# A change to a kernel

A Trainium2 kernel in raw Bass. Each change is traced through the code before it is run; then its result is given, and at the end why.

## The inputs

From the reference program:

~~~python
D_MODEL = 1024
BATCH = 1
SEQ = 2048
DEPTH = 1
CHUNK = 64
EPS = 1e-6
GLA_HEADS = 4
GLA_DK = 64
GLA_DV = 128
GLA_LOWRANK = 16
GLA_GATE_NORM = 16.0
GLA_QK = GLA_HEADS * GLA_DK
GLA_V = GLA_HEADS * GLA_DV
SWA_HEADS = 8
SWA_KV_HEADS = 2
SWA_HD = 64
SWA_WINDOW = 128
SWA_WIN_CHUNKS = max(1, SWA_WINDOW // CHUNK)
SWA_Q = SWA_HEADS * SWA_HD
SWA_KV = SWA_KV_HEADS * SWA_HD
MIX_WIDTH = GLA_V + SWA_Q
IN_SPLITS = (GLA_QK, GLA_QK, GLA_V, GLA_V, GLA_LOWRANK, SWA_Q, SWA_KV, SWA_KV)
IN_WIDTH = 2 * GLA_QK + 2 * GLA_V + GLA_LOWRANK + SWA_Q + 2 * SWA_KV
N_GROUPS = 4
EXP_PER_GROUP = 8
N_EXPERTS = N_GROUPS * EXP_PER_GROUP
TOP_K = 2
D_FF_EXPERT = 512
MOE_BLOCK = 256
kernel_name = "hymba_gla_swa_sink_hmoe_block"
_drawn_inputs = setup_inputs
def setup_inputs(seed: int = 0) -> dict:
    key = jax.random.key(seed)
    ks = jax.random.split(key, 20)
    f32 = jnp.float32
    L, D = DEPTH, D_MODEL
    nrm = lambda k, shape, s: jax.random.normal(k, shape, f32) * s
    return {
        "x": jax.random.normal(ks[0], (BATCH, SEQ, D), f32),
        "norm1_w": 1.0 + nrm(ks[1], (L, D), 0.02),
        "w_in": nrm(ks[2], (L, D, IN_WIDTH), D ** -0.5),
        "b_in": nrm(ks[3], (L, IN_WIDTH), 0.01),
        "gla_w_a2": nrm(ks[4], (L, GLA_LOWRANK, GLA_QK), GLA_LOWRANK ** -0.5),
        "gla_b_a2": nrm(ks[5], (L, GLA_QK), 0.1),
        "gla_norm_w": 1.0 + nrm(ks[6], (L, GLA_DV), 0.02),
        "swa_sinks": nrm(ks[7], (L, SWA_HEADS), 0.5),
        "w_out": nrm(ks[8], (L, MIX_WIDTH, D), MIX_WIDTH ** -0.5),
        "norm2_w": 1.0 + nrm(ks[9], (L, D), 0.02),
        "w_group": nrm(ks[10], (L, D, N_GROUPS), D ** -0.5),
        "b_group": nrm(ks[11], (L, N_GROUPS), 0.01),
        "w_router": nrm(ks[12], (L, D, N_EXPERTS), D ** -0.5),
        "b_router": nrm(ks[13], (L, N_EXPERTS), 0.01),
        "w_gate": nrm(ks[14], (L, N_EXPERTS, D, D_FF_EXPERT), D ** -0.5),
        "w_up": nrm(ks[15], (L, N_EXPERTS, D, D_FF_EXPERT), D ** -0.5),
        "w_down": nrm(ks[16], (L, N_EXPERTS, D_FF_EXPERT, D), D_FF_EXPERT ** -0.5),
        "final_norm_w": 1.0 + nrm(ks[17], (D,), 0.02),
    }
def setup_inputs(seed=0):
    import zlib
    import numpy as np
    out = dict(_drawn_inputs(seed))
    spreads = {}
    factors = {'b_in': 2.802,
     'gla_norm_w': 3.571,
     'swa_sinks': 27.568,
     'b_group': 18.276,
     'b_router': 4.728,
     'final_norm_w': 8.285,
     'norm2_w': 3.578}
    for name, (base, spread) in spreads.items():
        noise = np.random.default_rng([zlib.crc32(name.encode()), seed]).standard_normal(out[name].shape)
        drawn = base * np.exp(spread * noise) if base else spread * noise
        out[name] = __import__('jax').numpy.asarray(drawn.astype(out[name].dtype))
    for name, factor in factors.items():
        out[name] = (out[name] * factor).astype(out[name].dtype)
    return out
~~~

## The kernel

This version passes the check below. Parts that the changes do not touch are left out, as marked.

~~~python
from contextlib import ExitStack
import concourse.bass as bass
import numpy as np
from concourse import mybir
F32 = mybir.dt.float32
BF16 = mybir.dt.bfloat16
I32 = mybir.dt.int32
ALU = mybir.AluOpType
ACT = mybir.ActivationFunctionType
AX = mybir.AxisListType
P = 128
SEQ, D = 2048, 1024
NT = SEQ // P
KD = D // P
CHUNK = 64
EPS = 1e-6
HA, DK, DV, LOWRANK = 4, 64, 128, 16
HB, HD = 8, 64
WK = P + CHUNK
QKA, VA = HA * DK, HA * DV
NEG = -1.0e30
C_QK, C_V, C_G, C_LR, C_QB = 0, 2 * QKA, 2 * QKA + VA, 2 * QKA + 2 * VA, 2 * QKA + 2 * VA + LOWRANK
C_KB = C_QB + HB * HD
C_VB = C_KB + 2 * HD
IN_W = C_VB + 2 * HD
S_QB, S_KB, S_VB, S_LR = C_LR, C_LR + HB * HD, C_LR + HB * HD + 2 * HD, IN_W - LOWRANK
NG, EPG = 4, 8
NE = NG * EPG
NR = NG + NE
FF = 512
KF = FF // P
CAP = 256
MAIN = 160
NOV = 25
NSLOT = (NE + NOV) * CAP
TAIL = 32
SPARE = 2 * P
WIDTHS = (P, P + TAIL // 2, MAIN)
def wait(eng, sem, n):
    if not (isinstance(n, int) and n <= 0):
        eng.wait_ge(sem, n)
def wait_apart(eng, rider, *waits):
    waits = [(sem, n if isinstance(n, int) else eng.compute_val(n)) for sem, n in waits
             if not (isinstance(n, int) and n <= 0)]
    eng.wait_ge(*rider)
    for sem, n in waits:
        eng.wait_ge(sem, n)
CREDIT = 16
class Semaphores:
    def __init__(self, nc, ctx):
        self.made, self.nc, self.ctx = {}, nc, ctx
    def __call__(self, name):
        if name not in self.made:
            self.made[name] = self.ctx.enter_context(self.nc.semaphore(name))
        return self.made[name]
JOBS = [
# ... lines 57 to 62 left out
    ("pTp", 1, {"pT_ready": (3, 1)}), ("pTc0", 1, {"pT_ready": (3, 2)}),
    ("pTc1", 1, {"pT_ready": (3, 3)}), ("g", 0, {"g_ready": (1, 1)}),
    ("og0", 1, {"og_taken": (2, 1)}), ("og1", 1, {"og_taken": (2, 2)}),
    ("ob0", 1, {"ob_taken": (2, 1)}), ("ob1", 1, {"ob_taken": (2, 2)}),
    ("kv", 0, {"kblr_taken": (1, 1), "vb_ready": (1, 1)}), ("mixAT", 1, {"mixAT_taken": (1, 1)}),
    ("la", 0, {"ls_ready": (1, 1)}), ("qb", 0, {"qbT_ready": (1, 1)}),
    ("xTa", -1, {"uT_ready": (2, 1)}), ("xTb", -1, {"uT_ready": (2, 2)}),
    ("wo0", 1, {"h_ready": (2, 1)}), ("wo1", 1, {"h_ready": (2, 2)}),
    ("s0", 0, {"s_taken": (4, 1)}), ("s1", 0, {"s_taken": (4, 2)}),
    ("s2", 0, {"s_taken": (4, 3)}), ("s3", 0, {"s_taken": (4, 4)}),
    ("bb", 0, {"decays_ready": (1, 1)}), ("bl", 0, {"dec_ready": (1, 1)}),
]
INDEX = {name: k for k, (name, _, _) in enumerate(JOBS)}
def mixer(nc, sem, bank, A, C, scratch, ctx):
    def sb(name, shape, dt=F32):
        return ctx.enter_context(nc.sbuf_tensor(name, shape, dt))
# ... lines 79 to 82 left out
    norm1 = sb("norm1_sb", [P, KD])
# ... lines 84 to 89 left out
    cums = sb("cums", [P, 2, P])
    cind = sb("cind", [P, 2])
    causal = sb("causal", [P, P], I32)
    neghalf = sb("neghalf", [P, HA])
    x = sb("x_sb", [P, D])
    h = sb("h_sb", [P, 2, D])
    xn = sb("xn", [P, D])
    v2 = sb("v2_sb", [P, D])
    junk = sb("junk", [P, D], BF16)
    uT = sb("uT", [P, KD, P])
    u2T = sb("u2T", [P, KD, P])
    ss = sb("ss", [P, 16])
    qk = sb("qk_sb", [P, 2 * QKA])
    v = sb("v_sb", [P, 2, VA])
    g = sb("g_sb", [P, VA])
    gm = sb("gm", [P, VA])
    lrT = sb("lrT", [LOWRANK + 1, P])
    la_t = sb("la_t", [P, QKA])
    g_t = sb("g_t", [P, VA])
    ls = sb("ls_sb", [P, QKA])
    E = sb("decays", [P, 3, QKA])
    dec = sb("dec", [P, 4])
    qd = sb("qd", [P, QKA])
    ki = sb("ki", [P, QKA])
    ke = sb("ke", [P, QKA])
    qdkiT = sb("qdkiT", [P, 4, P])
    attm = sb("attm", [P, HA, P])
    S = sb("S", [P, 2, 2, DV])
# ... lines 118 to 129 left out
    nought = sb("nought", [P, 128])
    ident, norm2, logits = C["ident"], C["norm2"], C["logits"]
    m_, nm, sums, esink, den, rden = (sm[:, n, :] for n in range(6))
    b_tm_vb = b_tm[:, C_LR:C_LR + 2 * HD + LOWRANK]
    def loads(sp):
        sp.dma_start(x[:, :], A["x"][0:P, :]).then_inc(sem("x_loaded"), 16)
        for lo, hi in ((0, C_V), (C_V, C_G), (C_G, C_LR), (C_LR, IN_W)):
            for dst, src, end in ((S_KB, C_KB, IN_W), (S_LR, C_LR, C_QB), (S_QB, C_QB, C_KB)) if lo == C_LR else ((lo, lo, hi),):
                sp.dma_start(w_in[:, :, dst:dst + end - src], A["w_in"][0, :, src:end].rearrange("(k p) n -> p k n", p=P))\
                    .then_inc(sem("w_qb_loaded" if src == C_QB else f"w_in_loaded{lo}"), 16)
            if lo == C_QK:
                sp.dma_start(b_tm[:, 0:C_V], A["b_in"][0:1, 0:C_V].to_broadcast([P, C_V])).then_inc(sem("b_qk_loaded"), 16)
            if lo == C_V:
                sp.wait_ge(sem("xn_ready"), 1)
                sp.dma_start(x[:, :], A["x"][P:2 * P, :]).then_inc(sem("x_loaded"), 16)
            if lo == C_G:
                for dst, src in [(b_tm[:, C_V:C_LR], A["b_in"][0:1, C_V:C_LR].to_broadcast([P, C_LR - C_V])),
                                 (b_tm_vb[:, 0:2 * HD], A["b_in"][0:1, C_VB:IN_W].to_broadcast([P, 2 * HD])),
                                 (b_tm_vb[:, 2 * HD:], A["b_in"][0:1, C_LR:C_QB].to_broadcast([P, LOWRANK])),
                                 (b_fm[:, :], A["b_fm"]), (w_a2[:, :], A["w_a2"])]:
                    sp.dma_start(dst, src).then_inc(sem("consts"), 16)
        for dst, src in [(sinks[:, :], A["swa_sinks"].to_broadcast([P, HB])),
                         (gnorm[:, :], A["gla_norm_w"].to_broadcast([P, DV])),
                         (cums[:, :, :], A["c_cums"]), (cind[:, :], A["c_cind"]),
                         (causal[:, :], A["c_causal"]),
                         (alibi[:, :, :], A["c_alibi"])]:
            sp.dma_start(dst, src).then_inc(sem("late_consts"), 16)
        sp.dma_start(w_out[:, 0:HA, :], A["w_out"][0, 0:VA, :].rearrange("(k p) n -> p k n", p=P)).then_inc(sem("w_out_loaded"), 16)
        for gg in range(2):
            rows = A["w_out"][0, VA + gg * 4 * HD:VA + (gg + 1) * 4 * HD, :]
            sp.dma_start(w_out[gg * HD:(gg + 1) * HD, HA:KD, :], rows.rearrange("(c p) n -> p c n", p=HD)).then_inc(sem("w_out_loaded"), 16)
        sp.dma_start(w_r[:, :, 0:NG], A["w_group"][0].rearrange("(k p) n -> p k n", p=P)).then_inc(sem("w_out_loaded"), 16)
        sp.dma_start(w_r[:, :, NG:NR], A["w_router"][0].rearrange("(k p) n -> p k n", p=P)).then_inc(sem("w_out_loaded"), 16)
        sp.dma_start(b_r[:, 0:NG], A["b_group"].to_broadcast([P, NG])).then_inc(sem("w_out_loaded"), 16)
        sp.dma_start(b_r[:, NG:NR], A["b_router"].to_broadcast([P, NE])).then_inc(sem("w_out_loaded"), 16)
    def act_loads(act):
        first = [(neghalf[:, :], A["c_neghalf"]), (ident, A["c_ident"]), (norm1[:, :], A["norm1_t"]),
                 (norm2, A["norm2_t"]), (C["tie"][:, :], A["c_tie"])]
        for dst, src in first:
            act.dma_start(dst, src).then_inc(sem("first_consts"), 16)
    def clear_spare(sp):
        spare = scratch["h"][SEQ:SEQ + SPARE, :].rearrange("(b p) (r c) -> b p r c", p=P, c=128)
        src = nought[:, None, :].to_broadcast([P, D // 128, 128])
        for b in range(SPARE // P):
            sp.dma_start(spare[b], src).then_inc(sem("spare_cleared"), 16)
    FIRST, CONSTS, LATE, W_OUT = 5 * 16, 5 * 16, 6 * 16, 7 * 16
    rider = (sem("first_consts"), FIRST)
    def tile_rows(ap, t):
        return ap[t * P:(t + 1) * P, :] if isinstance(t, int) else ap[bass.ds(t * P, P), :]
    def sp_iter(sp, i, par):
        if not isinstance(i, int) or 1 <= i < NT - 1:
            wait_apart(sp, rider, (sem("xn_ready"), i + 1))
            nxt = i + 1 if isinstance(i, int) else (i + 1) & (NT - 1)
            sp.dma_start(x[:, :], tile_rows(A["x"], nxt)).then_inc(sem("x_loaded"), 16)
        if not isinstance(i, int) or i < NT:
            if isinstance(i, int) and i == 1:
                clear_spare(sp)
            wait_apart(sp, rider, (sem("h_stored"), 16 * (i - 1)),
                       (sem("v2_ready"), i - 1))
            sp.dma_start(h[:, par, :], tile_rows(A["x"], i)).then_inc(sem("xr_loaded"), 16)
        if not isinstance(i, int) or 1 <= i <= NT:
            wait_apart(sp, rider, (sem("h_ready"), 2 * i))
            sp.dma_start(tile_rows(scratch["h"], i - 1), h[:, 1 - par, :]).then_inc(sem("h_stored"), 16)
            wait_apart(sp, rider, (sem("v2_ready"), i))
            sp.dma_start(tile_rows(scratch["v2"], i - 1), v2[:, :]).then_inc(sem("v2_stored"), 16)
    def runs(k, i):
        lag = JOBS[k][1]
        return not isinstance(i, int) or 0 <= i - lag < NT + (lag < 0)
    def bank_free(k, i):
        j, it = k, i
        for _ in range(12):
            j -= 8
            if j < 0:
                j, it = j + len(JOBS), it - 1
            if isinstance(it, int) and it < -1:
                return []
            if runs(j, it):
                name, lag, taken = JOBS[j]
                return [(sem(s), (it - lag) * per + nth) for s, (per, nth) in taken.items()]
        return []
    def pe_iter(pe, i, par):
        bk = {name: bank[k % 8] for k, (name, _, _) in enumerate(JOBS)}
        def on(name):
            k = INDEX[name]
            if not runs(k, i):
                return False
            for s, n in bank_free(k, i):
                wait(pe, s, n)
            return True
        def transposes(name, src, n):
            for c in range(n):
                m = pe.transpose(bk[name][:, c * P:(c + 1) * P], src(c), ident)
            m.then_inc(sem(name + "_done"), 1)
        def project(name, lo, hi, col=0, stop_inc=True):
            for k in range(KD):
                m = pe.matmul(bk[name][:, col:col + hi - lo], uT[:, k, :], w_in[:, k, lo:hi],
                              start=k == 0, stop=k == KD - 1)
            return m
        def project_T(name, lo, hi, col):
            for k in range(KD):
                m = pe.matmul(bk[name][0:hi - lo, col:col + P], w_in[:, k, lo:hi], uT[:, k, :],
                              start=k == 0, stop=k == KD - 1)
            return m
        def transpose_x(t):
            wait(pe, sem("xn_ready"), t + 1)
            transposes("xTa", lambda c: xn[:, c * P:(c + 1) * P], 4)
            if not (isinstance(t, int) and t == 0):
                on("xTb")
            transposes("xTb", lambda c: xn[:, (4 + c) * P:(5 + c) * P], 4)
        def wo(n, chunks):
            if chunks[0] == HA:
                if not on(f"wo{n}"):
                    return
                if isinstance(i, int) and i == 1 and n == 0:
                    wait(pe, sem("w_out_loaded"), W_OUT)
                wait(pe, sem("ob_taken"), 2 * i)
            elif not runs(INDEX["wo0"], i):
                return
            for k in chunks:
                if k == 0:
                    wait(pe, sem("mixAT_taken"), i)
                m = pe.matmul(bk[f"wo{n}"][:, :], mixT[:, k, :], w_out[:, k, n * 512:(n + 1) * 512],
                              start=k == HA, stop=k == HA - 1)
            if k == HA - 1:
                m.then_inc(sem("wo_done"), 1)
        if isinstance(i, int) and i == 0:
            transpose_x(0)
        if on("qk"):
            if isinstance(i, int) and i == 0:
                wait(pe, sem(f"w_in_loaded{C_QK}"), 16)
            wait(pe, sem("uT_ready"), 2 * i + 2)
            project("qk", C_QK, C_V).then_inc(sem("qk_done"), 1)
        if on("qdki"):
# ... lines 263 to 282 left out
        if runs(INDEX["dS0"], i):
            wait_apart(pe, rider, *bank_free(INDEX["dS0"], i), *bank_free(INDEX["dS1"], i), (sem("ke_ready"), i))
            for hh in range(HA):
                a, pr = hh % 2, hh // 2
# ... lines 287 to 361 left out
        if on("qb"):
            if isinstance(i, int) and i == 0:
                wait(pe, sem("w_qb_loaded"), 16)
            for m_ in range(4):
                m = project_T("qb", S_QB + m_ * P, S_QB + (m_ + 1) * P, m_ * P)
                if m_ == 0:
                    on("la")
                    wait(pe, sem("vb_ready"), i + 1)
                    pe.transpose(bk["la"][0:LOWRANK, QKA:QKA + P], vb[:, par, 2 * HD:], ident).then_inc(sem("lrT_done"), 1)
                if m_ == 2:
                    wait(pe, sem("lrT_ready"), i + 1)
                    pe.matmul(bk["la"][:, 0:QKA], lrT[:, :], w_a2[:, :], start=True, stop=True).then_inc(sem("la_done"), 1)
            m.then_inc(sem("qb_done"), 1)
        if (not isinstance(i, int) or i + 1 < NT) and on("xTa"):
            transpose_x(i + 1)
# ... lines 377 to 389 left out
        if on("bb"):
            wait(pe, sem("ls_ready"), i + 1)
            if isinstance(i, int) and i == 0:
                wait(pe, sem("late_consts"), LATE)
# ... lines 394 to 396 left out
        if on("bl"):
            for pr in range(2):
                m = pe.matmul(bk["bl"][:, 2 * pr:2 * pr + 2], ls[:, pr * P:(pr + 1) * P], cind[:, :],
                              start=True, stop=True)
            m.then_inc(sem("bl_done"), 1)
    BK = {name: bank[k % 8] for k, (name, _, _) in enumerate(JOBS)}
    def act_iter(act, i, par):
        old = not isinstance(i, int) or 1 <= i <= NT
        new = not isinstance(i, int) or i < NT
        def square(t):
            wait(act, sem("x_loaded"), 16 * (t + 1))
            wait(act, sem("ss2_ready"), t - 2)
            act.activation(junk[:, :], x[:, :], ACT.Square, accum_out=ss[:, 0:1]).then_inc(sem("ss1_ready"), 1)
        if isinstance(i, int) and i == 0:
            square(0)
        if old:
# ... lines 413 to 416 left out
            for n, (name, dst) in enumerate((("pTp", pTp[:, :, :]), ("pTc0", pTc[:, 0:4, :]), ("pTc1", pTc[:, 4:8, :]))):
                wait(act, sem(name + "_done"), i)
                wait(act, sem("ob_done"), 2 * (i - 1))
                act.activation(dst.rearrange("p a b -> p (a b)"), BK[name][:, :], ACT.Copy).then_inc(sem("pT_ready"), 1)
        if not isinstance(i, int) or i + 1 < NT:
            wait(act, sem("rstd1_ready"), i + 1)
            square(i + 1)
        if old:
            for a in range(2):
                wait(act, sem("og_done"), 2 * (i - 1) + a + 1)
                if a == 0:
                    wait(act, sem("ss1_ready"), min(i + 2, NT) if isinstance(i, int) else i + 2)
                for pr in range(2):
                    hh = 2 * pr + a
# ... lines 431 to 451 left out
                .then_inc(sem("mixAT_taken"), 1)
        if new:
            wait(act, sem("lrT_done"), i + 1)
            wait(act, sem("la_done"), i)
            act.activation(lrT[0:LOWRANK, :], BK["la"][0:LOWRANK, QKA:QKA + P], ACT.Copy).then_inc(sem("lrT_ready"), 1)
            wait(act, sem("la_done"), i + 1)
            wait(act, sem("ls_ready"), i)
            act.activation(la_t[:, :], BK["la"][:, 0:QKA], ACT.Abs).then_inc(sem("la_abs"), 1)
            act.wait_ge(sem("la_abs"), 2 * i + 1)
            act.activation(la_t[:, :], la_t[:, :], ACT.Exp, scale=-1.0).then_inc(sem("la_abs"), 1)
            act.wait_ge(sem("la_abs"), 2 * i + 2)
            act.activation(la_t[:, :], la_t[:, :], ACT.Ln, bias=1.0).then_inc(sem("la_ln"), 1)
            wait(act, sem("qb_done"), i + 1)
            for n in range(4):
                m = act.activation(qbT[:, n, :], BK["qb"][:, n * P:(n + 1) * P], ACT.Identity, bias=b_fm[:, n:n + 1])
# ... lines 467 to 474 left out
        if old:
            wait(act, sem("h_ready"), 2 * i)
            wait(act, sem("ssg_ready"), 2 * i)
            act.activation(junk[:, :], h[:, 1 - par, :], ACT.Square, accum_out=ss[:, 8:9]).then_inc(sem("ss2_ready"), 1)
        if new:
            wait(act, sem("lsg_ready"), i + 1)
# ... lines 481 to 483 left out
            act.activation(E[:, 0:2, :].rearrange("p a b -> p (a b)"), BK["bb"][:, :], ACT.Exp)
            act.activation(E[:, 2, :], BK["bb"][:, 0:QKA], ACT.Exp, scale=-1.0).then_inc(sem("decays_ready"), 1)
            wait(act, sem("bl_done"), i + 1)
            wait(act, sem("S_ready"), i)
            act.activation(dec[:, :], BK["bl"][:, 0:4], ACT.Exp).then_inc(sem("dec_ready"), 1)
            wait(act, sem("nm_ready"), i + 1)
            for hh in range(HB):
                act.activation(sc[:, hh, :], sc[:, hh, :], ACT.Exp, bias=nm[:, hh:hh + 1], accum_out=sums[:, hh:hh + 1])
            act.activation(esink, esink, ACT.Exp).then_inc(sem("exps_ready"), 1)
    def dve_iter(v_, i, par):
        old = not isinstance(i, int) or 1 <= i <= NT
        new = not isinstance(i, int) or i < NT
        old2 = not isinstance(i, int) or 2 <= i
        dve = nc.vector
        def normalise_x(t):
            wait(v_, sem("rstd1_ready"), t + 1)
            if not isinstance(t, int) or t >= 1:
                wait(v_, sem("xTb_done"), t)
            dve.tensor_scalar(xn[:, :], x[:, :], ss[:, 1:2], None, ALU.mult).then_inc(sem("xn_ready"), 1)
        def spread_x(t):
            for n, name in enumerate(("xTa", "xTb")):
                wait(v_, sem(name + "_done"), t + 1)
                wait(v_, sem("qb_done"), t)
                dve.tensor_tensor(uT[:, 4 * n:4 * n + 4, :], BK[name][:, :].rearrange("p (a b) -> p a b", a=4),
                                  norm1[:, 4 * n:4 * n + 4].unsqueeze(2).to_broadcast([P, 4, P]), ALU.mult)\
                    .then_inc(sem("uT_ready"), 1)
        if isinstance(i, int) and i == 0:
            dve.memset(nought[:, :], 0.0).then_inc(sem("filled"), 1)
            dve.memset(lrT[:, :], 1.0).then_inc(sem("filled"), 1)
            dve.memset(attm[:, :, :], 0.0).then_inc(sem("filled"), 1)
            dve.memset(S[:, 0, :, :], 0.0).then_inc(sem("filled"), 1)
            dve.memset(kb[:, :, 0:CHUNK], 0.0).then_inc(sem("filled"), 1)
            wait(v_, sem("first_consts"), FIRST)
            normalise_x(0)
            spread_x(0)
        if old:
# ... lines 520 to 522 left out
            dve.scalar_tensor_tensor(qd[:, :], qk[:, 0:QKA], DK ** -0.5, E[:, 0, :], ALU.mult, ALU.mult)
            dve.tensor_tensor(ki[:, :], qk[:, QKA:], E[:, 2, :], ALU.mult).then_inc(sem("qdki_ready"), 1)
            dve.tensor_tensor(ke[:, :], qk[:, QKA:], E[:, 1, :], ALU.mult).then_inc(sem("ke_ready"), 1)
            wait(v_, sem("exps_ready"), i)
            dve.tensor_tensor(den, sums, esink, ALU.add).then_inc(sem("den_steps"), 1)
# ... lines 528 to 534 left out
        if new:
# ... lines 536 to 540 left out
            wait(v_, sem("qk_done"), i + 1)
            dve.tensor_tensor(qk[:, :], BK["qk"][:, :], b_tm[:, C_QK:C_V], ALU.add).then_inc(sem("qk_ready"), 1)
        if old2:
            for n, name in enumerate(("u2Ta", "u2Tb")):
                wait(v_, sem(name + "_done"), i - 1)
                wait(v_, sem("router_done"), i - 2)
                dve.tensor_tensor(u2T[:, 4 * n:4 * n + 4, :], BK[name][:, :].rearrange("p (a b) -> p a b", a=4),
                                  norm2[:, 4 * n:4 * n + 4].unsqueeze(2).to_broadcast([P, 4, P]), ALU.mult)\
                    .then_inc(sem("u2T_ready"), 1)
        if old:
            for a in range(2):
                if isinstance(i, int) and i == 1:
                    wait(v_, sem("filled"), 5)
                wait_apart(v_, rider, (sem("og_done"), 2 * (i - 1)),
                           (sem("att_done"), 2 * (i - 1) + a + 1))
                dve.copy_predicated(attm[:, a::2, :], causal[:, None, :].to_broadcast([P, 2, P]),
# ... lines 557 to 570 left out
        if new:
            wait(v_, sem("v_done"), i + 1)
            if isinstance(i, int) and i == 0:
                wait(v_, sem("consts"), CONSTS)
            dve.tensor_tensor(v[:, par, :], BK["v"][:, :], b_tm[:, C_V:C_G], ALU.add).then_inc(sem("v_ready"), 1)
            if not isinstance(i, int) or i + 1 < NT:
                normalise_x(i + 1)
        if old2:
            wait(v_, sem("router_done"), i - 1)
            t = i - 2
            dst = logits[:, t, :] if isinstance(t, int) else logits[:, bass.ds(t, 1), :].rearrange("p o n -> p (o n)")
            dve.tensor_tensor(dst, BK["router"][:, 0:NR], b_r[:, :], ALU.add).then_inc(sem("logits_ready"), 1)
        if new:
            wait(v_, sem("g_done"), i + 1)
            wait(v_, sem("gm_ready"), i)
            dve.tensor_tensor(g[:, :], BK["g"][:, :], b_tm[:, C_G:C_LR], ALU.add).then_inc(sem("g_ready"), 1)
        if old:
            wait(v_, sem("rstdg_ready"), i)
# ... lines 589 to 597 left out
        if new:
            wait(v_, sem("kblr_taken"), i + 1)
            wait(v_, sem("ob_done"), 2 * i)
            dve.tensor_tensor(vb[:, par, :], BK["kv"][:, P:2 * P + LOWRANK], b_tm_vb, ALU.add).then_inc(sem("vb_ready"), 1)
            if not isinstance(i, int) or i >= 1:
                dve.tensor_copy(vlo[:, :], vb[64:128, 1 - par, 0:2 * HD]).then_inc(sem("vlo_ready"), 1)
            wait(v_, sem("kb_halves"), i + 1)
            dve.tensor_copy(kb[64:128, 0, CHUNK:], kb[0:64, 0, CHUNK:])
            dve.tensor_copy(kb[0:64, 1, CHUNK:], kb[64:128, 1, CHUNK:]).then_inc(sem("kb_ready"), 1)
            wait(v_, sem("la_ln"), i + 1)
            wait(v_, sem("bl_done"), i)
            dve.scalar_tensor_tensor(ls[:, :], BK["la"][:, 0:QKA], 0.0, la_t[:, :], ALU.min, ALU.subtract)\
                .then_inc(sem("ls_ready"), 1)
            if not isinstance(i, int) or i + 1 < NT:
                spread_x(i + 1)
        if old:
            wait(v_, sem("xr_loaded"), 16 * i)
            for n in range(2):
                wait(v_, sem("wo_done"), 2 * (i - 1) + n + 1)
                hs = h[:, 1 - par, n * 512:(n + 1) * 512]
                dve.tensor_tensor(hs, BK[f"wo{n}"][:, :], hs, ALU.add).then_inc(sem("h_ready"), 1)
        if new:
            wait(v_, sem("g_ln"), i + 1)
# ... lines 621 to 623 left out
                wait(v_, sem("late_consts"), LATE)
# ... lines 625 to 639 left out
        if old:
            wait(v_, sem("rstd2_ready"), i)
            wait(v_, sem("v2_stored"), 16 * (i - 1))
            wait(v_, sem("u2Tb_done"), i - 1)
            dve.tensor_scalar(v2[:, :], h[:, 1 - par, :], ss[:, 9:10], None, ALU.mult).then_inc(sem("v2_ready"), 1)
    def pool_iter(po, i, par):
        old = not isinstance(i, int) or 1 <= i <= NT
        new = not isinstance(i, int) or i < NT
        pool = nc.gpsimd
        def rstd(ready, done, step, n_ready, n_done, src, dst, width, count, *also):
            wait_apart(po, rider, (sem(ready), n_ready), *also)
            pool.tensor_scalar(src, src, 1.0 / count, EPS, ALU.mult, ALU.add).then_inc(sem(step), 1)
            wait(po, sem(step), n_done)
            pool.tensor_tensor(dst, src, neghalf[:, 0:width], ALU.pow).then_inc(sem(done), 1)
        def rstd_x(t):
            rstd("ss1_ready", "rstd1_ready", "mean1", t + 1, t + 1, ss[:, 0:1], ss[:, 1:2], 1, D,
                 (sem("xn_ready"), t))
        if isinstance(i, int) and i == 0:
            rstd_x(0)
        if not isinstance(i, int) or i + 1 < NT:
            rstd_x(i + 1)
        if old:
            rstd("ssg_ready", "rstdg_ready", "meang", 2 * i, i, ss[:, 4:8], ss[:, 12:16], HA, DV,
# ... lines 663 to 667 left out
                wait(po, sem("late_consts"), LATE)
# ... lines 669 to 675 left out
def pipeline(eng, step):
    step(eng, 0, 0)
    step(eng, 1, 1)
    with eng.Fori(1, NT // 2) as pair:
        step(eng, 2 * pair, 0)
        step(eng, 2 * pair + 1, 1)
    step(eng, NT, 0)
    step(eng, NT + 1, 1)
def host_constants():
# ... lines 685 to 691 left out
    return {
# ... lines 693 to 699 left out
        "c_tie": np.tile(np.arange(EPG, 0, -1, dtype=np.float32), (P, 1)),
        "c_cols": np.tile(np.arange(NE, dtype=np.float32) * CAP, (P, 1)),
        "c_ovj": np.arange(NOV, dtype=np.float32)[None, :],
        "c_tok": (1 + np.arange(NT)[None, :] * P + np.arange(P)[:, None]).astype(np.float32),
        "c_rep": np.concatenate([np.tile(np.eye(P, TAIL, dtype=np.float32), (1, P // TAIL)),
                                 np.arange(P, dtype=np.float32)[:, None] // TAIL,
                                 (SEQ + 1 + np.arange(2) * P + np.arange(P)[:, None])], 1).astype(np.float32),
        "c_iota": np.tile(np.arange(P, dtype=np.float32), (P, 1)),
    }
def routing(nc, sem, bank, A, K, scratch, ctx):
    def sb(name, shape, dt=F32):
        return ctx.enter_context(nc.sbuf_tensor(name, shape, dt))
    rank_c = sb("rank_c", [P, P])
    ones = sb("ones", [P, P])
# ... lines 714 to 718 left out
    NCOL = NSLOT // P
# ... lines 720 to 733 left out
    OH = sb("OH", [P, 2, NT, NE])
# ... lines 735 to 744 left out
    def sp_loads(sp):
        wait(sp, sem("logits_ready"), NT)
        sp.wait_ge(sem("v2_stored"), 16 * NT)
        for dst, src in ((rank_c[:, :], A["c_rank"]), (cols[:, :], A["c_cols"]),
                         (ovj[:, :], A["c_ovj"]), (tok[:, :], A["c_tok"]), (iota[:, :], A["c_iota"]),
                         (rep[:, :], A["c_rep"])):
            sp.dma_start(dst, src).then_inc(sem("route_consts"), 16)
    def act_part(act):
        act.wait_ge(sem("route_args"), 1)
        act.activation(pg[:, :, :], eg[:, :, :], ACT.Exp).then_inc(sem("route_exps"), 1)
        act.wait_ge(sem("route_args"), 2)
        act.activation(mx[:, 1, :], mx[:, 1, :], ACT.Exp).then_inc(sem("route_exps"), 1)
    def flat(t):
        return t[:, :, :].rearrange("p e t -> p (e t)")
    def pe_part(pe):
# ... lines 760 to 762 left out
        pe.matmul(bank[0][:, :], ones[:, :], flat(OHcum), start=False, stop=True)
        pe.matmul(bank[1][:, 0:NE], ones[:, :], tot[:, :], start=True, stop=True).then_inc(sem("ranks_done"), 1)
        for g in range(2 * NT):
            if g % PART == 0:
# ... lines 767 to 769 left out
        pe.wait_ge(sem("spread_args"), 1)
        pe.matmul(bank[3][:, 0:NE], rep[:, 0:P], idx_f[:, :], start=True, stop=True).then_inc(sem("slot_sums"), 1)
        for g in range(2 * NT):
            if g % PART == 0:
# ... lines 774 to 779 left out
    PART = 8
# ... lines 781 to 783 left out
        def link(ins):
            steps[0] += 1
            ins.then_inc(sem("route_steps"), 1)
            v_.wait_ge(sem("route_steps"), steps[0])
# ... lines 788 to 796 left out
        def first_max(out, diff, tmp, m, n):
            link(dve.scalar_tensor_tensor(tmp, diff, 0.0, tie[:, None, EPG - n:EPG].to_broadcast([P, NT, n]), ALU.is_equal, ALU.mult))
            link(dve.tensor_reduce(m, tmp, AX.X, ALU.max))
            link(dve.tensor_tensor(out, tmp, m.unsqueeze(2).to_broadcast([P, NT, n]), ALU.is_equal))
# ... lines 801 to 906 left out
def experts(nc, sem, bank, A, K, scratch, W, ctx):
    def sb(name, shape, dt=F32):
        return ctx.enter_context(nc.sbuf_tensor(name, shape, dt))
    xT = sb("xT", [P, KD, CAP])
# ... lines 911 to 915 left out
    ident, norm2, meta, idx, xg = K["ident"], K["norm2"], K["meta"], K["idx"], K["xg"]
# ... lines 917 to 919 left out
    G, U, XB, YB = bank[0:2], bank[2:4], bank[4:6], bank[6:8]
    def after(eng, pre, name, n):
        eng.wait_ge(sem(pre + name), n + CREDIT)
    def credit(eng, *names):
        for pre in ("m_", "o_"):
            for name in names:
                eng.sem_inc(sem(pre + name), CREDIT)
    def load(sp, pre, which, e):
        dst, name = {"g": (wg, "w_gate"), "u": (wu, "w_up"), "d": (wd, "w_down")}[which]
        src = A[name][0, e:e + 1] if isinstance(e, int) else A[name][0, bass.ds(e, 1)]
        sp.dma_start(dst, src.rearrange("e (k p) n -> p (e k) n", p=P)).then_inc(sem(f"{pre}{name}_loaded"), 16)
    def put_back(po, pre, src, col, quarters=False):
        table = scratch["h"].rearrange("t (q c) -> (t q) c", q=4) if quarters else scratch["h"]
        po.indirect_dma_start(out=table, out_offset=bass.IndirectOffsetOnAxis(ap=putc[:, col:col + 1], axis=0),
                              in_=src, in_offset=None, compute_op=ALU.add).then_inc(sem(pre + "y_put"), 16)
    def scatter(po, pre, n, col):
        after(po, pre, "yA_taken", 2 * n + 2)
        after(po, pre, "yD_taken", n + 1 if pre == "m_" else 2 * n + 2)
        nc.gpsimd.tensor_copy(putc[:, :], put[:, bass.ds(col, 2)] if not isinstance(col, int) else put[:, col:col + 2])\
            .then_inc(sem(pre + "put_index_ready"), 1)
        wait_apart(po, meta_rider, (sem(pre + "put_index_ready"), n + 1))
        put_back(po, pre, y[:, 0, :], 0)
        if pre == "m_":
            put_back(po, pre, yt, 1, quarters=True)
        else:
            put_back(po, pre, y[:, 1, :], 1)
    def scattered(po, pre, n):
        wait_apart(po, meta_rider, (sem(pre + "y_put"), 32 * n))
        po.sem_inc(sem(pre + "y_free"), 1)
    def gather(po):
        po.indirect_dma_start(out=xg[:, 0, :], in_=scratch["v2"], out_offset=None,
                              in_offset=bass.IndirectOffsetOnAxis(ap=idxc[:, 0:1], axis=0)).then_inc(sem("m_xg_loaded"), 16)
        po.indirect_dma_start(out=xt, in_=scratch["v2"].rearrange("t (q c) -> (t q) c", q=4), out_offset=None,
                              in_offset=bass.IndirectOffsetOnAxis(ap=idxc[:, 1:2], axis=0)).then_inc(sem("m_xt_loaded"), 16)
    def gather_over(po):
        for part in range(2):
            po.indirect_dma_start(out=xg[:, part, :], in_=scratch["v2"], out_offset=None,
                                  in_offset=bass.IndirectOffsetOnAxis(ap=idxc[:, part:part + 1], axis=0))\
                .then_inc(sem("o_xg_loaded"), 16)
    def copy_index(po, pre, n, col):
        wait_apart(po, meta_rider, (sem(pre + "x_done"), (3 if pre == "m_" else 4) * n + CREDIT))
        nc.gpsimd.tensor_copy(idxc[:, :], idx[:, bass.ds(col, 2)] if not isinstance(col, int) else idx[:, col:col + 2])\
            .then_inc(sem(pre + "index_ready"), 1)
        wait_apart(po, meta_rider, (sem(pre + "index_ready"), n + 1))
    def pe_x(pe, n, steps):
        for j in steps:
            if j == 0:
                wait(pe, sem("m_xg_loaded"), 16 * (n + 1))
                after(pe, "m_", "xT_ready", 3 * n)
            if j == 2:
                wait(pe, sem("m_xt_loaded"), 16 * (n + 1))
                after(pe, "m_", "xT_ready", 3 * n + 1)
            for c in range(4 if j < 2 else 2):
                src = xg[:, 0, (4 * j + c) * P:(4 * j + c + 1) * P] if j < 2 else xt[:, c * P:(c + 1) * P]
                m = pe.transpose(XB[j % 2][:, c * P:(c + 1) * P], src, ident)
            m.then_inc(sem("m_x_done"), 1)
    def pe_x_over(pe, n, steps):
        pre = "o_"
        for j in steps:
            if j == 0:
                wait(pe, sem(f"{pre}xg_loaded"), 32 * (n + 1))
            after(pe, pre, "xT_ready", 4 * n + j - 1)
            for kk in range(2):
                c = slice((2 * j + kk) * P, (2 * j + kk + 1) * P)
                for part in range(2):
                    m = pe.transpose(XB[j % 2][:, kk * CAP + part * P:kk * CAP + (part + 1) * P], xg[:, part, c], ident)
            m.then_inc(sem(pre + "x_done"), 1)
# ... lines 987 to 1005 left out
    def pe_up(pe, pre, n, w):
        for m_ in range(KF):
            if m_ == 0:
                wait(pe, sem(f"{pre}w_up_loaded"), 16 * (n + 1))
                after(pe, pre, "h_ready", 4 * n)
            elif m_ >= 2:
                after(pe, pre, "h_ready", 4 * n + m_ - 1)
            for k in range(KD):
                m = pe.matmul(U[m_ % 2][:, 0:w], wu[:, k, m_ * P:(m_ + 1) * P], xT[:, k, 0:w], start=k == 0, stop=k == KD - 1)
            m.then_inc(sem(pre + "u_done"), 1)
# ... lines 1016 to 1039 left out
    def act_chunk(act, pre, n):
# ... lines 1041 to 1046 left out
        col = 2 * n if pre == "m_" else 2 * NE + 2 * n
        act.activation(gatec[:, :], weight[:, bass.ds(col, 2)], ACT.Copy).then_inc(sem(pre + "gate_ready"), 1)
        after(act, pre, "gate_ready", n + 1)
        after(act, pre, "y_free", n)
# ... lines 1051 to 1070 left out
    def dve_x_over(v_, n, steps):
        pre = "o_"
        for j in steps:
            after(v_, pre, "x_done", 4 * n + j + 1)
            after(v_, pre, "u_done", 4 * n)
            nc.vector.tensor_tensor(xT[:, 2 * j:2 * j + 2, :], XB[j % 2][:, :].rearrange("p (a b) -> p a b", a=2),
                                    norm2[:, 2 * j:2 * j + 2].unsqueeze(2).to_broadcast([P, 2, CAP]), ALU.mult)\
                .then_inc(sem(pre + "xT_ready"), 1)
    def dve_h(v_, pre, n):
        n_ = MAIN if pre == "m_" else CAP
        for m_ in range(KF):
            after(v_, pre, "sg_ready", 4 * n + m_ + 1)
            after(v_, pre, "u_done", 4 * n + m_ + 1)
            after(v_, pre, "d_done", 3 * n)
            nc.vector.tensor_tensor(hT[:, m_, 0:n_], U[m_ % 2][:, 0:n_], sg[:, m_, 0:n_], ALU.mult)\
                .then_inc(sem(pre + "h_ready"), 1)
    def dve_y(v_, pre, n, part):
        if part or pre == "m_":
            after(v_, pre, "gate_ready", n + 1)
            after(v_, pre, "y_free", n)
        after(v_, pre, "d_done", 3 * n + 3 - 2 * part)
        nc.vector.tensor_scalar(y[:, part, 512:D], (YB, G)[part][1][:, :], gatec[:, part:part + 1], None, ALU.mult)\
            .then_inc(sem(pre + "yD_taken"), 1)
    return (credit, load, scatter, scattered, gather, gather_over, copy_index, pe_x, pe_x_over, pe_chunk, act_chunk,
            dve_x, dve_x_over, dve_h, dve_y)
def by_width(eng, cls, body, of=lambda w: w):
    def among(lo, hi):
        kinds = {of(w) for w in WIDTHS[lo:hi]}
        if len(kinds) == 1:
            body(max(w for w in WIDTHS[lo:hi]))
            return
        mid = 1 if lo == 0 else (lo + hi) // 2
        with eng.If(cls < mid):
            among(lo, mid)
        with eng.Else():
            among(mid, hi)
    among(0, len(WIDTHS))
def finish(nc, sem, A, scratch, W, ctx):
    def sb(name, shape, dt=F32):
        return ctx.enter_context(nc.sbuf_tensor(name, shape, dt))
    PIECES = ((0, 1), (1, 4), (4, 12), (12, 16))
# ... lines 1112 to 1117 left out
    def dve_first(v_):
        nc.vector.memset(fk[:, 0:1], EPS).then_inc(sem("puts_ready"), 1)
        nc.vector.memset(fk[:, 1:2], -0.5).then_inc(sem("puts_ready"), 1)
    def sp_first(sp):
        sp.dma_start(fw[:, :], A["final_norm_w"].rearrange("(o n) -> o n", o=1).to_broadcast([P, D])).then_inc(sem("fw_loaded"), 16)
    def sp_tiles(sp):
        for n, (lo, hi) in enumerate(PIECES):
            dst = W[:, lo * D:hi * D].rearrange("p (t d) -> p t d", d=D) if lo < NT - 4 else h_rest[:, :, :]
            sp.dma_start(dst, scratch["h"][lo * P:hi * P, :].rearrange("(t p) d -> p t d", p=P)).then_inc(sem(f"h_back{n}"), 16)
        for t in range(NT):
            sp.wait_ge(sem("sum_o_ready"), t + 1)
            sp.dma_start(A["out"][t * P:(t + 1) * P, :], hc[t]).then_inc(sem("out_stored"), 16)
    def pool_tiles(po):
        for t in range(NT):
            po.wait_ge(sem("fmean_ready"), t + 1)
            nc.gpsimd.tensor_tensor(fs[:, t, 1:2], fs[:, t, 0:1], fk[:, 1:2], ALU.pow).then_inc(sem("froot_ready"), 1)
    def act_tiles(act):
        for t in range(NT):
            for n, (lo, _) in enumerate(PIECES):
                if lo == t:
                    act.wait_ge(sem(f"h_back{n}"), 16)
            act.activation(fjunk[:, t % 2, :], hc[t], ACT.Square, scale=D ** -0.5, accum_out=fs[:, t, 0:1])\
                .then_inc(sem("fss_ready"), 1)
            act.wait_ge(sem("fss_ready"), t + 1)
            act.activation(fs[:, t, 0:1], fs[:, t, 0:1], ACT.Identity, bias=fk[:, 0:1]).then_inc(sem("fmean_ready"), 1)
    def dve_tiles(v_):
        v_.wait_ge(sem("fw_loaded"), 16)
        for t in range(NT):
            v_.wait_ge(sem("froot_ready"), t + 1)
            nc.vector.scalar_tensor_tensor(hc[t], hc[t], fs[:, t, 1:2], fw[:, :], ALU.mult, ALU.mult)\
                .then_inc(sem("sum_o_ready"), 1)
    return sp_first, dve_first, sp_tiles, pool_tiles, act_tiles, dve_tiles
def program(nc, A):
    with ExitStack() as ctx:
        sem = Semaphores(nc, ctx)
        bank = [ctx.enter_context(nc.psum_tensor(f"bank{n}", [P, 512], F32)) for n in range(8)]
        def sb(name, shape, dt=F32):
            return ctx.enter_context(nc.sbuf_tensor(name, shape, dt))
        ident, norm2, logits = sb("ident", [P, P]), sb("norm2_sb", [P, KD]), sb("logits", [P, NT, NR])
# ... lines 1157 to 1160 left out
        K = {"put": put, "weight": weight, "ident": ident[:, :], "norm2": norm2[:, :], "logits": logits, "tie": tie, "gates": gates, "dest": dest[:, :],
             "idx": idx[:, :], "meta": meta}
        scratch = {"h": nc.dram_tensor("h_dram", (SEQ + SPARE, D), F32).ap(), "v2": nc.dram_tensor("v2_dram", (SEQ, D), F32).ap()}
        with ExitStack() as mem:
            mix_sp_loads, mix_act_loads, mix_sp, mix_pe, mix_act, mix_dve, mix_pool = mixer(nc, sem, bank, A, K, scratch, mem)
        wts = ctx.enter_context(nc.sbuf_tensor("wts", [P, 3 * KD * FF], F32))
# ... lines 1167 to 1176 left out
        def chunk_class(eng, e):
            return eng.value_load(meta[0:1, e:e + 1] if isinstance(e, int) else meta[0:1, bass.ds(e, 1)],
                                  min_val=0, max_val=len(WIDTHS) - 1)
        def overflow(eng, body):
            n_over = eng.value_load(meta[0:1, NE + NOV:NE + NOV + 1], min_val=0, max_val=NOV)
            with eng.If(n_over > 0):
                eng.wait_ge(sem("m_y_free"), NE + CREDIT)
                eng.nop()
                with eng.Fori(0, NOV) as j:
                    with eng.If(j < n_over):
                        body(j)
                eng.nop()
        @block.sync
        def _(sp):
# ... lines 1191 to 1194 left out
            with sp.Fori(1, NT // 2) as pair:
                mix_sp(sp, 2 * pair, 0)
                mix_sp(sp, 2 * pair + 1, 1)
            sp.wait_ge(sem("qb_done"), NT)
            load(sp, "m_", "g", 0)
            mix_sp(sp, NT, 0)
# ... lines 1201 to 1207 left out
            def expert(e):
                for which, done in (("g", "g_done"), ("u", "u_done"), ("d", "d_done")):
                    per = 3 if which == "d" else 4
                    wait_apart(sp, (sem("meta_ready"), 1), (sem("m_" + done), per * e + per + CREDIT))
                    load(sp, "m_", which, e + 1)
            with sp.Fori(0, NE - 1) as e:
                expert(e)
            def over(j):
                e = sp.value_load(meta[0:1, bass.ds(NE + j, 1)], min_val=0, max_val=NE - 1)
                wait_apart(sp, (sem("meta_ready"), 1), (sem("o_d_done"), 3 * j + CREDIT))
                for which in "gud":
                    load(sp, "o_", which, e)
# ... lines 1220 to 1234 left out
            def over(j):
                pe_x_over(pe, j, range(4))
                pe_chunk(pe, "o_", j, CAP, lambda steps: None)
            overflow(pe, over)
        @block.scalar
        def _(act):
            mix_act_loads(act)
            credit(act, "sg_ready", "yA_taken", "gate_ready")
            pipeline(act, mix_act)
            rt_act(act)
            act.wait_ge(sem("meta_ready"), 1)
            act.wait_ge(sem("puts_ready"), 4)
            with act.Fori(0, NE) as e:
                act_chunk(act, "m_", e)
            overflow(act, lambda j: act_chunk(act, "o_", j))
            fin_act(act)
# ... lines 1251 to 1263 left out
            def over(j):
                dve_x_over(v_, j, range(4))
                dve_h(v_, "o_", j)
                dve_y(v_, "o_", j, 1)
                dve_y(v_, "o_", j, 0)
# ... lines 1269 to 1290 left out
            def over(j):
                copy_index(po, "o_", j, 2 * (NE + j))
                gather_over(po)
                scatter(po, "o_", j, 2 * (NE + j))
                wait_apart(po, (sem("meta_ready"), 1), (sem("o_y_put"), 32 * j + 32))
                po.sem_inc(sem("o_y_free"), 1)
                po.nop()
# ... lines 1298 to 1301 left out
            fin_pool(po)
def kernel(**inputs):
    import concourse.bacc as bacc
    from concourse.bass_utils import run_bass_kernel_spmd
    a = {k: np.ascontiguousarray(v) for k, v in inputs.items()}
    a["x"] = a["x"].reshape(SEQ, D)
    a["norm1_t"] = np.ascontiguousarray(a.pop("norm1_w").reshape(KD, P).T)
    a["norm2_t"] = np.ascontiguousarray(a.pop("norm2_w").reshape(KD, P).T)
    b = a["b_in"][0]
    a["b_fm"] = np.ascontiguousarray(np.stack([b[C_QB + n * P:C_QB + (n + 1) * P] for n in range(5)], 1))
    a["w_a2"] = np.concatenate([a.pop("gla_w_a2")[0], a.pop("gla_b_a2")], 0)
    a.update(host_constants())
    nc = bacc.Bacc("TRN2", target_bir_lowering=False, num_devices=1)
    A = {k: nc.dram_tensor(k + "_in", v.shape, mybir.dt.from_np(v.dtype), kind="ExternalInput").ap() for k, v in a.items()}
    A["out"] = nc.dram_tensor("out", (SEQ, D), F32, kind="ExternalOutput").ap()
# ... lines 1317 to 1320 left out
~~~

## The check

Each version is built for the chip and then run in the instruction-level simulator with its race detector on. The run must end, and the outputs must be finite and agree with the reference within bounds. A version can fail by a data race, a semaphore race, a deadlock, NaN or inf, wrong values, a read of memory that it has not written, or a refusal by the build. The simulator fills memory that was never written with NaN and refuses most reads of bytes that still belong to an earlier tile.

## Change 1, to the kernel above

~~~diff
--- before.py
+++ after.py
@@ -93,7 +93,9 @@
     neghalf = sb("neghalf", [P, HA])
     x = sb("x_sb", [P, D])
     h = sb("h_sb", [P, 2, D])
-    xn = sb("xn", [P, D])
+    xT = sb("xT_in", [P, KD, P])
+    ones = sb("ones_row", [P, P])
+    diag = sb("rstd_diag", [P, P])
     v2 = sb("v2_sb", [P, D])
     junk = sb("junk", [P, D], BF16)
     uT = sb("uT", [P, KD, P])
@@ -104,9 +106,8 @@
     g = sb("g_sb", [P, VA])
     gm = sb("gm", [P, VA])
     lrT = sb("lrT", [LOWRANK + 1, P])
-    la_t = sb("la_t", [P, QKA])
+    ls = la_t = sb("la_t", [P, QKA])
     g_t = sb("g_t", [P, VA])
-    ls = sb("ls_sb", [P, QKA])
     E = sb("decays", [P, 3, QKA])
     dec = sb("dec", [P, 4])
     qd = sb("qd", [P, QKA])
@@ -133,6 +134,7 @@
     b_tm_vb = b_tm[:, C_LR:C_LR + 2 * HD + LOWRANK]
     def loads(sp):
         sp.dma_start(x[:, :], A["x"][0:P, :]).then_inc(sem("x_loaded"), 16)
+        sp.dma_start(xT[:, :, :], A["x_t"][0]).then_inc(sem("xT_loaded"), 16)
         for lo, hi in ((0, C_V), (C_V, C_G), (C_G, C_LR), (C_LR, IN_W)):
             for dst, src, end in ((S_KB, C_KB, IN_W), (S_LR, C_LR, C_QB), (S_QB, C_QB, C_KB)) if lo == C_LR else ((lo, lo, hi),):
                 sp.dma_start(w_in[:, :, dst:dst + end - src], A["w_in"][0, :, src:end].rearrange("(k p) n -> p k n", p=P))\
@@ -140,8 +142,10 @@
             if lo == C_QK:
                 sp.dma_start(b_tm[:, 0:C_V], A["b_in"][0:1, 0:C_V].to_broadcast([P, C_V])).then_inc(sem("b_qk_loaded"), 16)
             if lo == C_V:
-                sp.wait_ge(sem("xn_ready"), 1)
+                sp.wait_ge(sem("ss1_ready"), 1)
                 sp.dma_start(x[:, :], A["x"][P:2 * P, :]).then_inc(sem("x_loaded"), 16)
+                sp.wait_ge(sem("uT_ready"), 2)
+                sp.dma_start(xT[:, :, :], A["x_t"][1]).then_inc(sem("xT_loaded"), 16)
             if lo == C_G:
                 for dst, src in [(b_tm[:, C_V:C_LR], A["b_in"][0:1, C_V:C_LR].to_broadcast([P, C_LR - C_V])),
                                  (b_tm_vb[:, 0:2 * HD], A["b_in"][0:1, C_VB:IN_W].to_broadcast([P, 2 * HD])),
@@ -178,9 +182,12 @@
         return ap[t * P:(t + 1) * P, :] if isinstance(t, int) else ap[bass.ds(t * P, P), :]
     def sp_iter(sp, i, par):
         if not isinstance(i, int) or 1 <= i < NT - 1:
-            wait_apart(sp, rider, (sem("xn_ready"), i + 1))
+            wait_apart(sp, rider, (sem("ss1_ready"), i + 1))
             nxt = i + 1 if isinstance(i, int) else (i + 1) & (NT - 1)
             sp.dma_start(x[:, :], tile_rows(A["x"], nxt)).then_inc(sem("x_loaded"), 16)
+            wait_apart(sp, rider, (sem("uT_ready"), 2 * i + 2))
+            src = A["x_t"][nxt] if isinstance(nxt, int) else A["x_t"][bass.ds(nxt, 1)].rearrange("o p k q -> p (o k) q")
+            sp.dma_start(xT[:, :, :], src).then_inc(sem("xT_loaded"), 16)
         if not isinstance(i, int) or i < NT:
             if isinstance(i, int) and i == 1:
                 clear_spare(sp)
@@ -231,11 +238,8 @@
                               start=k == 0, stop=k == KD - 1)
             return m
         def transpose_x(t):
-            wait(pe, sem("xn_ready"), t + 1)
-            transposes("xTa", lambda c: xn[:, c * P:(c + 1) * P], 4)
-            if not (isinstance(t, int) and t == 0):
-                on("xTb")
-            transposes("xTb", lambda c: xn[:, (4 + c) * P:(5 + c) * P], 4)
+            wait(pe, sem("diag_ready"), t + 1)
+            pe.matmul(bk["xTa"][:, 0:P], ones[:, :], diag[:, :], start=True, stop=True).then_inc(sem("xTa_done"), 1)
         def wo(n, chunks):
             if chunks[0] == HA:
                 if not on(f"wo{n}"):
@@ -455,7 +459,7 @@
             wait(act, sem("la_done"), i)
             act.activation(lrT[0:LOWRANK, :], BK["la"][0:LOWRANK, QKA:QKA + P], ACT.Copy).then_inc(sem("lrT_ready"), 1)
             wait(act, sem("la_done"), i + 1)
-            wait(act, sem("ls_ready"), i)
+            wait(act, sem("bl_done"), i)
             act.activation(la_t[:, :], BK["la"][:, 0:QKA], ACT.Abs).then_inc(sem("la_abs"), 1)
             act.wait_ge(sem("la_abs"), 2 * i + 1)
             act.activation(la_t[:, :], la_t[:, :], ACT.Exp, scale=-1.0).then_inc(sem("la_abs"), 1)
@@ -498,16 +502,18 @@
         def normalise_x(t):
             wait(v_, sem("rstd1_ready"), t + 1)
             if not isinstance(t, int) or t >= 1:
-                wait(v_, sem("xTb_done"), t)
-            dve.tensor_scalar(xn[:, :], x[:, :], ss[:, 1:2], None, ALU.mult).then_inc(sem("xn_ready"), 1)
+                wait(v_, sem("xTa_done"), t)
+            dve.tensor_scalar(diag[:, :], ident, ss[:, 1:2], None, ALU.mult).then_inc(sem("diag_ready"), 1)
         def spread_x(t):
-            for n, name in enumerate(("xTa", "xTb")):
-                wait(v_, sem(name + "_done"), t + 1)
-                wait(v_, sem("qb_done"), t)
-                dve.tensor_tensor(uT[:, 4 * n:4 * n + 4, :], BK[name][:, :].rearrange("p (a b) -> p a b", a=4),
-                                  norm1[:, 4 * n:4 * n + 4].unsqueeze(2).to_broadcast([P, 4, P]), ALU.mult)\
-                    .then_inc(sem("uT_ready"), 1)
+            wait(v_, sem("xTa_done"), t + 1)
+            wait(v_, sem("xT_loaded"), 16 * (t + 1))
+            wait(v_, sem("qb_done"), t)
+            for k in range(KD):
+                m = dve.scalar_tensor_tensor(uT[:, k, :], xT[:, k, :], norm1[:, k:k + 1], BK["xTa"][:, 0:P], ALU.mult, ALU.mult)
+                if k % 4 == 3:
+                    m.then_inc(sem("uT_ready"), 1)
         if isinstance(i, int) and i == 0:
+            dve.memset(ones[:, :], 1.0)
             dve.memset(nought[:, :], 0.0).then_inc(sem("filled"), 1)
             dve.memset(lrT[:, :], 1.0).then_inc(sem("filled"), 1)
             dve.memset(attm[:, :, :], 0.0).then_inc(sem("filled"), 1)
@@ -605,7 +611,6 @@
             dve.tensor_copy(kb[64:128, 0, CHUNK:], kb[0:64, 0, CHUNK:])
             dve.tensor_copy(kb[0:64, 1, CHUNK:], kb[64:128, 1, CHUNK:]).then_inc(sem("kb_ready"), 1)
             wait(v_, sem("la_ln"), i + 1)
-            wait(v_, sem("bl_done"), i)
             dve.scalar_tensor_tensor(ls[:, :], BK["la"][:, 0:QKA], 0.0, la_t[:, :], ALU.min, ALU.subtract)\
                 .then_inc(sem("ls_ready"), 1)
             if not isinstance(i, int) or i + 1 < NT:
@@ -653,7 +658,7 @@
             pool.tensor_tensor(dst, src, neghalf[:, 0:width], ALU.pow).then_inc(sem(done), 1)
         def rstd_x(t):
             rstd("ss1_ready", "rstd1_ready", "mean1", t + 1, t + 1, ss[:, 0:1], ss[:, 1:2], 1, D,
-                 (sem("xn_ready"), t))
+                 (sem("diag_ready"), t))
         if isinstance(i, int) and i == 0:
             rstd_x(0)
         if not isinstance(i, int) or i + 1 < NT:
@@ -1305,6 +1310,7 @@
     from concourse.bass_utils import run_bass_kernel_spmd
     a = {k: np.ascontiguousarray(v) for k, v in inputs.items()}
     a["x"] = a["x"].reshape(SEQ, D)
+    a["x_t"] = np.ascontiguousarray(a["x"].reshape(NT, P, KD, P).transpose(0, 3, 2, 1))
     a["norm1_t"] = np.ascontiguousarray(a.pop("norm1_w").reshape(KD, P).T)
     a["norm2_t"] = np.ascontiguousarray(a.pop("norm2_w").reshape(KD, P).T)
     b = a["b_in"][0]
~~~

### Trace

1. Hunks in order.
 - `xn` goes; `xT` [P,8,128], `ones` and `diag` [P,128] come in.
 - `ls` becomes another name for `la_t`.
 - `loads` adds `xT_loaded` and waits on `ss1_ready` 1 and `uT_ready` 2.
 - `sp_iter` waits `ss1_ready` i+1 for `x` and `uT_ready` 2i+2 for `xT`.
 - `transpose_x` becomes one matmul into columns 0:128 of bank `xTa`. `on("xTb")` and the `xTb` writes go.
 - ACT's Abs waits `bl_done` i instead of `ls_ready` i.
 - `normalise_x` writes `diag`.
 - `spread_x` becomes eight operations, all reading `BK["xTa"]`, with increments at k=3 and k=7.
 - `ones` gets a memset with no increment.
 - DVE loses its `bl_done` wait before `ls`.
 - Pool waits `diag_ready`.
 - The host adds `x_t`.
 - `JOBS` is not edited.

2. Space: 4096+1024 bytes leave per partition, 4096+512+512 enter, so the net is zero. The names `xT_in`, `ones_row` and `rstd_diag` do not clash with the printed `xT`, `ones` or `x_t_in`.

3. Are the values right? The Trainium skill's TensorE page gives `lhsT.T @ rhs`. The result is out[m,n] = sum over k of 1·diag[k,n] = rstd[n] on every partition. `x_t` is [t, token, k, p] transposed by (0,3,2,1) to [t, p, k, token]. So `uT[p,k,token]` is x·norm1·rstd, the old product. The dynamic slice `"o p k q -> p (o k) q"` gives [128,8,128], which matches. The new `scalar_tensor_tensor` has one PSUM tensor, one SBUF tensor and a [P,1] SBUF scalar, which is legal on VectorE.

4. Who writes `ones` before PE reads it? The memset precedes `normalise_x(0)` on the DVE. PE waits `diag_ready` t+1, whose increment rides a later DVE instruction. VectorE is strict FIFO, with a drain between operations, and `qd`, which carries no increment before `ki` signals, uses the same form. `ident` and `norm1` are covered by `wait(v_, sem("first_consts"), FIRST)`.

5. `x` reuse: its remaining printed reader is `square`. For tile 1, SP waits `ss1_ready` 1. In iteration 7 it waits 8, meaning squares 0..7 are finished, then loads tile 8. At i=15 in the loop nxt is 0, it waits 16, and the load serves `square(16)`. The counts agree: 17 loads, so `x_loaded` reaches 272.

6. `xT` reuse: tile 1 waits `uT_ready` 2. Iteration i waits 2i+2, whose last increment is at k=7 of `spread_x(i)`, after all eight reads. At i=15 it waits 32, and the load feeds `spread_x(16)`, which wants 272. There are 2+15 loads, so 272 is reached.

7. Can the new SP waits lock? `uT_ready` 2 at start needs `xTa_done` 1, hence `diag_ready` 1, the Pool root and `square(0)`, plus the first `xT` load. All of these are issued before the wait or on other queues. In iteration i, SP iteration i-1 already waited `v2_ready` i-1, the end of DVE iteration i-1, which lies after `spread_x(i)`. For i=1 the spread needs `qb_done` 1, and the weights for it are queued before `sp_iter(1)`. No cycle appears.

8. `diag` and `ss`: DVE overwrites `diag` after `xTa_done` t, so matmul t-1 has read it. Pool overwrites `ss[:,1:2]` after `diag_ready` t, so the reader has finished. `square(i+1)` still waits `rstd1_ready` i+1. These close.

9. The `ls`/`la_t` alias: bb and bl of iteration i-1 read it on PE, and `bl_done` i follows both because matmuls complete in program order. ACT waits that before Abs. DVE writes `ls` only after `la_ln` i+1, which follows Abs, so the removed DVE wait is carried by ACT. The DVE update is in place, element onto the same element. This closes.

10. Bank `xTb` is no longer written, so does a link in the rotation vanish? Eight jobs before `xTb` stands `og1`; eight after stands `bl`. `bl` waits `uT_ready` 2(i+1)+2 = 2i+4. The lines that raise `og_taken` are left out. PE's in-order stream does reach `on("xTa")` first, but that wait covers only og0, `og_taken` 2(i-1)+1. If DVE is the taker in its `rstdg_ready` block, that block precedes `spread_x(i+1)`, and 2i+4 carries it. The taker itself is unseen, so this stays unresolved.

11. Bank `xTa`: who writes it next, and on what wait? Counting eight on from `xTa`: xTb, wo0, wo1, s0, s1, s2, s3, bb. So `bb` shares the bank. Its entry is `("xTa", -1, {"uT_ready": (2, 1)})`, and `bank_free` gives (i+1)·2+1 = 2i+3.
 - i=0: the wait is 3. `spread_x(0)` left 2, and `spread_x(1)` makes 3 at k=3.
 - i=7: the wait is 17. 16 stood before, and k=3 of `spread_x(8)` makes 17.
 - i=15: the wait is 33, made by k=3 of `spread_x(16)`.

 Formerly the first increment followed the only read of `xTa`, the second half being in `xTb`. Now k=4..7 still read `BK["xTa"][:, 0:P]` after that increment.

12. Does another wait before `bb` on PE cover k=7? `bb` itself waits `ls_ready` i+1, raised before `spread_x(i+1)`, and at i=0 `late_consts`. The bank waits of the jobs between are:
 - wo0 and wo1: `ob_taken`;
 - s0: `kblr_taken` and `vb_ready`;
 - s1: `mixAT_taken`;
 - s2: `ls_ready`;
 - s3: `qbT_ready`.

 The printed DVE producers among these precede the spread. `wo` waits `ob_taken` and `mixAT_taken`. The value 2i+4 is demanded only by `bl`, after `bb`, and by `qk` of the next iteration. Lines 377 to 389, where the s jobs are presumably issued, are left out, so a stronger wait there cannot be excluded by sight.

13. Does `bb` touch the same bytes? ACT reads `BK["bb"][:, :]` whole after `bb_done`, so `bb` fills columns 0:512, including 0:128, on all partitions. A TensorE write and a VectorE read of one bank and quadrant are then unordered. The Trainium skill's PSUM page calls that a collision and says to guard by bank. Values could be wrong as well: k=4..7 could multiply by cumulative decays instead of rstd.

14. Ranking: the `bb` write against the reads of k=4..7 exists from iteration 0 in every printed ordering, and a detector that follows semaphores needs no unlucky timing. The bl/og1 link is only possible. No hang, build refusal or uninitialised read was found. The forecast is a data race on the PSUM bank shared by `xTa` and `bb`, since `uT_ready` 2i+3 now releases the bank four reads too soon.

Verdict before the run: it fails with a data race (chance of passing: 8 in 100).

### Result

The version failed with a data race.

~~~text
PsumBankConflict: PSUM bank conflict (core 0): PE WRITE(bank6) and the earlier DVE READ(bank6) both use PSUM bank 6, partitions 0-31, and nothing orders them: the earlier instruction is DVE instruction #31 and engine PE is only synchronized with DVE instructions through #27.
Prior Instruction I-2707 : DVE TensorScalarPtr out=[dt.float32@uT_set+896:[[1024, 128], [1, 128]]] in=[dt.float32@xT_in_set+896:[[1024, 128], [1, 128]], dt.float32@norm1_sb_set+7:[[8, 128], [1, 1]], dt.float32@bank6_set:[[512, 128], [1, 128]]] op0=AluOpType.mult reverse0=False op1=AluOpType.mult reverse1=False apply_transpose=False is_tensor_scalar_addr=False is_scalar_tensor_tensor=True is_tensor_tensor_scan=False negate_second_output=False  update:S[uT_ready]++1
Current Instruction I-465 :  PE Matmult wait:S[late_consts]>=96 out=[dt.float32@bank6_set:[[512, 128], [1, 256]]] in=[dt.float32@la_t_set:[[256, 128], [1, 256]], dt.float32@cums_set:[[256, 128], [1, 128]]] start_tensor_calc=True stop_tensor_calc=True tile_size=(128, 128) tile_position=(0, 0) 
~~~

## Trying a fix

Step 11 found this fault, and step 13 the overlapping bytes. DVE instruction #31 is k=7 of `spread_x(1)`, still reading bank6; PE's `bb` matmul is ordered only through #27, k=3. The `xTa` entry in `JOBS` has to release at the second increment, which mends every successor.

~~~diff
--- before.py
+++ after.py
@@ -67,5 +67,5 @@
     ("kv", 0, {"kblr_taken": (1, 1), "vb_ready": (1, 1)}), ("mixAT", 1, {"mixAT_taken": (1, 1)}),
     ("la", 0, {"ls_ready": (1, 1)}), ("qb", 0, {"qbT_ready": (1, 1)}),
-    ("xTa", -1, {"uT_ready": (2, 1)}), ("xTb", -1, {"uT_ready": (2, 2)}),
+    ("xTa", -1, {"uT_ready": (2, 2)}), ("xTb", -1, {"uT_ready": (2, 2)}),
     ("wo0", 1, {"h_ready": (2, 1)}), ("wo1", 1, {"h_ready": (2, 2)}),
     ("s0", 0, {"s_taken": (4, 1)}), ("s1", 0, {"s_taken": (4, 2)}),
~~~

`bb` now waits `uT_ready` 2i+4, the increment on k=7 of `spread_x(i+1)`: 4 at i=0 and 34 at i=15. That increment depends on `xTa_done` and `qb_done`, raised by PE instructions ahead of `bb`, so no cycle appears. Space does not change. The remaining risk is the missing `xTb` write between `og1` and `bl`; `mixAT_taken`, awaited in `wo`, likely carries that order. Left-out lines could still hide another race. Chance of passing: 86 in 100.

The patched version passed the check.

The pass confirms that `(2, 2)` closes the fault: `bb` now waits for the last of the eight reads, and for no work beyond it. It gives up only the overlap of `bb` with k=4 to k=7. `xTb` already counted to the second increment, so no printed entry needs the same mending. That `mixAT_taken` carries the order from `og1` to `bl` stays a guess at left-out lines, and the patched version was not run on a chip.

## Why change 1 failed

The count that frees a PSUM bank has to be raised by the bank's last read or by something ordered after it, unless another wait of the next writer covers that read. The Trainium skill's PSUM page says to guard by bank and quadrant. Before the change the first `uT_ready` increment rode on the only read of `xTa`'s bank. On a chip an overlap raises `PSUM_COLLISION`, and late reads could take `bb`'s data as rstd; not run.

The trace in hindsight. The forecast was right, and steps 11 to 13 decided it. Step 12's open doubt about lines 377 to 389 is settled by the first run: no wait there covers k=7.

Step 10 leaves the link between `bl` and `og1` open. The patched version keeps that link as change 1 left it, and it passed, so the check found that order in place; which wait carries it the run does not show.

To carry over. When several reads of a PSUM bank replace one, check that the semaphore count which frees the bank for its next writer is raised by the last read or after it, not by an earlier increment kept from the old split, unless another wait of that writer covers the last read.
